# A change to a kernel

A Trainium2 kernel in Tile for eight cores. Each change is traced through the code before it is run; then its result is given, and at the end why.

## The inputs

From the reference program:

~~~python
D_MODEL = 1024
BATCH = 1
SEQ = 2048
DEPTH = 2
GRID_W = 64
CTX_LEN = 256
N_MIXERS = 2
BLK = 128
WINDOW = 128
ROPE_BASE = 10000.0
EPS = 1e-6
NEG_INF = -1e30
A_HEADS = 16
A_KV_HEADS = 4
A_GROUP = A_HEADS // A_KV_HEADS
A_HEAD_DIM = 64
A_WIDTH = A_HEADS * A_HEAD_DIM
A_KV_WIDTH = A_KV_HEADS * A_HEAD_DIM
A_IN = A_WIDTH + 2 * A_KV_WIDTH + A_WIDTH
B_HEADS = 16
B_NOPE = 64
B_ROPE = 32
B_V = 64
B_Q_RANK = 256
B_KV_RANK = 128
B_WIDTH = B_HEADS * B_V
B_IN = B_Q_RANK + B_KV_RANK + B_ROPE + B_WIDTH
kernel_name = "hybrid_swa_sink_mla_dit_prefix"
_drawn_inputs = setup_float32
def setup_float32(seed: int = 0) -> dict:
    key = jax.random.key(0)
    ks = jax.random.split(key, 24)
    f = jnp.float32
    D = D_MODEL
    def w(k, shape, fan_in):
        return jax.random.normal(k, shape, f) * fan_in ** -0.5
    def gain(k, n):
        return 1.0 + 0.02 * jax.random.normal(k, (n,), f)
    return {
        "x": jax.random.normal(ks[0], (BATCH, SEQ, D), f),
        "c": jax.random.normal(ks[1], (BATCH, D), f),
        "ctx": jax.random.normal(ks[2], (BATCH, CTX_LEN, D), f),
        "c_ctx": jax.random.normal(ks[3], (D,), f),
        "norm_g_0": gain(ks[4], D),
        "ada_w_0": w(ks[5], (D, 3 * D), D),
        "ada_b_0": 0.02 * jax.random.normal(ks[6], (3 * D,), f),
        "a_w_in_0": w(ks[7], (D, A_IN), D),
        "a_sinks_0": 0.5 * jax.random.normal(ks[8], (A_HEADS,), f),
        "a_w_o_0": w(ks[9], (A_WIDTH, D), A_WIDTH),
        "norm_g_1": gain(ks[10], D),
        "ada_w_1": w(ks[11], (D, 3 * D), D),
        "ada_b_1": 0.02 * jax.random.normal(ks[12], (3 * D,), f),
        "b_w_in_1": w(ks[13], (D, B_IN), D),
        "b_q_norm_1": gain(ks[14], B_Q_RANK),
        "b_w_uq_1": w(ks[15], (B_Q_RANK, B_HEADS * (B_NOPE + B_ROPE)), B_Q_RANK),
        "b_kv_norm_1": gain(ks[16], B_KV_RANK),
        "b_w_ukv_1": w(ks[17], (B_KV_RANK, B_HEADS * (B_NOPE + B_V)), B_KV_RANK),
        "b_w_o_1": w(ks[18], (B_WIDTH, D), B_WIDTH),
        "final_g": gain(ks[19], D),
    }
def setup_float32(seed=0):
    import zlib
    import numpy as np
    out = dict(_drawn_inputs(seed))
    spreads = {}
    factors = {'norm_g_0': 8.0,
     'ada_b_0': 3.583,
     'a_sinks_0': 8.0,
     'norm_g_1': 8.0,
     'ada_b_1': 4.819,
     'b_q_norm_1': 8.0,
     'b_kv_norm_1': 8.0,
     'final_g': 2.824}
    for name, (base, spread) in spreads.items():
        noise = np.random.default_rng([zlib.crc32(name.encode()), seed]).standard_normal(out[name].shape)
        drawn = base * np.exp(spread * noise) if base else spread * noise
        out[name] = __import__('jax').numpy.asarray(drawn.astype(out[name].dtype))
    for name, factor in factors.items():
        out[name] = (out[name] * factor).astype(out[name].dtype)
    return out
def setup_inputs():
    return {k: jnp.asarray(v).astype(jnp.bfloat16) for k, v in setup_float32(0).items()}
~~~

## The kernel

This version passes the check below. Parts that the changes do not touch are left out, as marked.

~~~python
import numpy as np
import ml_dtypes
import concourse.bass as bass
import concourse.tile as tile
from concourse import mybir
F16 = mybir.dt.float16
BF = mybir.dt.bfloat16
F32 = mybir.dt.float32
ACTF = mybir.ActivationFunctionType
ALU = mybir.AluOpType
AX = mybir.AxisListType
GROUPS = [list(range(8))]
ALL = ("core_a", "core_b", "hbm")
EPS = 1e-6
def input_shard_spec():
    return {
        "x": (None, ALL, None),
        "ctx": (None, ALL, None),
        "ada_w_0": (None, ALL),
        "ada_w_1": (None, ALL),
        "ada_b_0": (ALL,),
        "ada_b_1": (ALL,),
        "b_w_uq_1": (None, ALL),
        "b_w_ukv_1": (None, ALL),
    }
def _angles(rot_dim):
    nf = rot_dim // 4
    inv = 10000.0 ** (-np.arange(nf, dtype=np.float64) / nf)
    t = np.arange(2048)
    ar = (t // 64)[:, None] * inv
    ac = (t % 64)[:, None] * inv
    return np.concatenate([ar, ar, ac, ac], axis=-1)
def _tables():
# ... lines 34 to 43 left out
    for p in range(8):
# ... lines 45 to 49 left out
        mask[p, :, 0, 128:256] = right
        mask[p, :, 0, 256:384] = none if p == 0 else left
        mask[p, :, 1, 0:128] = left
        mask[p, :, 1, 256:384] = none if p == 7 else right
        mask[p, :, 0, 384:512] = left.T
        mask[p, :, 0, 512:640] = right.T
        mask[p, :, 1, 384:512] = none if p == 0 else left.T
        mask[p, :, 1, 512:640] = none if p == 7 else right.T
    b = _angles(32)
    cb, sb = np.cos(b), np.sin(b)
# ... lines 60 to 68 left out
def kernel(tc, ins, outs):
    nc = tc.nc
    V, A, G, T, S = nc.vector, nc.scalar, nc.gpsimd, nc.tensor, nc.sync
# ... lines 72 to 75 left out
    PSUM = bass.MemoryType.PSUM
    with (
        tc.tile_pool(name="k", bufs=1) as kp,
        tc.tile_pool(name="w", bufs=2) as wp,
        tc.tile_pool(name="ps", bufs=1, space=PSUM) as pp,
        tc.tile_pool(name="dr", bufs=1, space=bass.MemoryType.DRAM) as dp,
    ):
        A.preload_act_table_set("natural_log_exp_and_others")
        BANKS = dict(bk=6, po=1, fl=1)
        def acc(dt=F32, n=512, tag="bk"):
            return pp.tile([128, n], dt, tag=tag, name=tag, bufs=BANKS[tag])
        def rows(src):
            return src.rearrange("(r c) -> r c", c=128)
        vec = kp.tile([16, 128], BF, name="vec")
        S.dma_start(out=vec[0:8, :], in_=rows(ins["c"][0, :]))
        A.dma_start(out=vec[8:16, :], in_=rows(ins["c_ctx"][:]))
        adaw = [None, None]
        adaw[0] = kp.tile([128, 8, 384], BF, tag="s60", name="adaw0")
        S.dma_start(out=adaw[0][:], in_=ins["ada_w_0"][:, :].rearrange("(k p) c -> p k c", p=128))
        xall = kp.tile([128, 2, 1024], BF, tag="xall", name="xall")
        xc = kp.tile([32, 1024], BF, tag="xc", name="xc")
        vec2 = [kp.tile([n, 128], BF, name=f"vec2{i}") for i, n in enumerate((11, 14))]
# ... lines 98 to 105 left out
        A.dma_start(out=xall[:], in_=ins["x"][0].rearrange("(t p) d -> p t d", p=128))
        A.dma_start(out=xc[:], in_=ins["ctx"][0])
        id32 = kp.tile([128, 128], F32, name="id32")
        G.memset(id32[:], 1.0)
        G.affine_select(out=id32[:], in_=id32[:], pattern=[[-1, 128]], compare_op=ALU.is_equal, fill=0.0, base=0, channel_multiplier=1)
        idbf = kp.tile([128, 128], BF, name="idbf")
        G.tensor_copy(idbf[:], id32[:])
        id16 = kp.tile([128, 128], F16, name="id16")
        G.tensor_copy(id16[:], id32[:])
        pair = kp.tile([128, 128], F32, name="pair")
        G.tensor_copy(pair[:, 0:64], id32[:, 0:64])
        G.tensor_tensor(out=pair[:, 0:64], in0=pair[:, 0:64], in1=id32[:, 64:128], op=ALU.add)
        G.tensor_copy(pair[:, 64:128], pair[:, 0:64])
        ehot = kp.tile([128, 128], F16, name="ehot")
# ... lines 120 to 122 left out
        epst = kp.tile([128, 1], F32, name="epst")
        V.memset(epst[:], EPS)
        ones = kp.tile([128, 128], BF, name="ones")
        V.memset(ones[:], 1.0)
        ss = kp.tile([128, 3], F32, name="ss")
        V.memset(ss[:], 1.0)
        rs = kp.tile([128, 3], F32, name="rs")
        vecT = kp.tile([128, 25], F32, name="vecT")
        def vec_part(i):
            c0, n = ((0, 11), (11, 14))[i]
            vps2 = acc(BF, 1024, "po")
            T.transpose(vps2[:, 0:n], vec2[i][:], idbf[0:n, 0:n])
            V.tensor_copy(vecT[:, c0:c0 + n], vps2[:, 0:n])
        ada = kp.tile([128, 2, 2, 24], F32, name="ada")
        modA = kp.tile([128, 2, 2, 8], F32, name="modA")
        am = [kp.tile([128, 3, 2], F32, name=f"am{l}") for l in range(2)]
        def ada_mm(l):
            ps_ = acc(tag="fl")
            for t in range(3):
                for k in range(8):
                    T.matmul(ps_[:, t * 4:t * 4 + 4], lhsT=adaw[l][:, k, t * 128:(t + 1) * 128],
                             rhs=scT[:, k].rearrange("p a b -> p (a b)"), start=k == 0, stop=k == 7)
            p4 = ps_[:, 0:12].rearrange("p (t a b) -> p t a b", a=2, b=2)
            V.tensor_tensor(out=am[l][:], in0=p4[:, :, 0, :],
                            in1=vecT[:, ro[f"ada_b_{l}"]:ro[f"ada_b_{l}"] + 3].unsqueeze(2).to_broadcast([128, 3, 2]), op=ALU.add)
            V.tensor_tensor(out=am[l][:], in0=p4[:, :, 1, :], in1=am[l][:], op=ALU.add)
        def ada_ex(l):
            aG = kp.tile([128, 8, 6], F32, name=f"aG{l}")
            with tc.collective(replica_groups=GROUPS, shared_outs=[aG[:]], sems=1) as cc:
                inc = cc.remote_dma_broadcast_einops(aG[:], am[l][:].rearrange("p a b -> p (a b)"), remote_sem=cc.sems[0],
                                                     repeat="R p f -> S p R f")
                cc.wait_inc(cc.sems[0], inc, acquire=[aG[:]])
            V.tensor_copy(ada[:, l].rearrange("p c (s t) -> p s t c", t=3), aG[:].rearrange("p s (t c) -> p s t c", t=3))
            gT = vecT[:, ro[f"norm_g_{l}"]:ro[f"norm_g_{l}"] + 8].unsqueeze(1).to_broadcast([128, 2, 8])
            V.scalar_tensor_tensor(modA[:, l], ada[:, l, :, 8:16], 1.0, gT, ALU.add, ALU.mult)
        with tc.manual_schedule(engines={mybir.EngineType.Activation, mybir.EngineType.DVE}):
            vps = acc(BF, 1024, "po")
            T.transpose(vps[:, 0:16], vec[:], idbf[0:16, 0:16])
            cT = kp.tile([128, 16], F32, name="cT")
            V.tensor_copy(cT[:], vps[:, 0:16])
            se = kp.tile([128, 16], F32, name="se")
            A.activation(se[:], cT[:], ACTF.Exp, scale=-1.0)
            V.tensor_scalar(se[:], se[:], 1.0, None, ALU.add)
            V.reciprocal(se[:], se[:])
            V.tensor_mul(se[:], se[:], cT[:])
            scT = kp.tile([128, 8, 2, 2], F16, name="scT")
# ... lines 169 to 174 left out
            wkv = kp.tile([128, 8, 512], BF, tag="s8", name="wkv")
            V.tensor_copy(wkv[:, 0:8, 0:1], am[0][:, 0, 0:1].unsqueeze(1).to_broadcast([128, 8, 1]))
            junk = wp.tile([128, 1024], BF, tag="junk", name="junk")
            A.activation(junk[:], xall[:, 0, :], ACTF.Square, scale=1.0 / 32, accum_out=ss[:, 0:1])
            junk = wp.tile([128, 1024], BF, tag="junk", name="junk")
            V.tensor_tensor_reduce(out=junk[:], in0=xall[:, 1, :], in1=xall[:, 1, :], scale=1.0 / 1024, scalar=0.0,
                                   op0=ALU.mult, op1=ALU.add, accum_out=ss[:, 1:2])
            junk = wp.tile([128, 1024], BF, tag="junk", name="junk")
            A.activation(junk[:32], xc[:], ACTF.Square, scale=1.0 / 32, accum_out=ss[:32, 2:3])
            A.activation(rs[:], ss[:], ACTF.Ln, bias=epst[:])
            A.activation(rs[:], rs[:], ACTF.Exp, scale=-0.5)
        ada_ex(0)
        win = ins["a_w_in_0"][:, :].rearrange("(k p) c -> p k c", p=128)
        for hf in range(4):
            S.dma_start(out=wkv[:, hf * 2:hf * 2 + 2, :], in_=win[:, hf * 2:hf * 2 + 2, 1024:1536])
        wq = wp.tile([128, 8, 1024], BF, tag="wbig", name="wq", bufs=3)
# ... lines 191 to 197 left out
        dg = [kp.tile([128, 2, 128], F16, name=f"dg{i}") for i in range(3)]
# ... lines 199 to 202 left out
        hi = kp.tile([128, 8, 288], F16, tag="hlat", name="hi")
        lo = kp.tile([128, 8, 288], F16, tag="lo", name="lo")
# ... lines 205 to 208 left out
        uc = kp.tile([128, 8, 32], F32, tag="rb", name="uc")
        V.tensor_tensor(out=uc[:], in0=pyc[:, 0:256].rearrange("p (k c) -> p k c", k=8),
                        in1=modA[:, 0, 1, :].unsqueeze(2).to_broadcast([128, 8, 32]), op=ALU.mult)
        G.tensor_tensor(out=uc[:], in0=uc[:], in1=ada[:, 0, 1, 0:8].unsqueeze(2).to_broadcast([128, 8, 32]), op=ALU.add)
        G.tensor_copy(hi[:, :, 256:288], uc[:])
        G.tensor_tensor(out=lo[:, :, 256:288], in0=uc[:], in1=hi[:, :, 256:288], op=ALU.subtract)
        for kk in range(4):
# ... lines 216 to 222 left out
            for d in range(2):
                k = 2 * kk + d
                u_ = wp.tile([128, 256], F32, tag="sile", name="u", bufs=3)
                y_ = py_[:, d * 256:d * 256 + 256]
                if d == 0:
                    V.tensor_scalar(u_[:], y_, modA[:, 0, 0, k:k + 1], ada[:, 0, 0, k:k + 1], ALU.mult, ALU.add)
                    A.copy(hi[:, k, 0:256], u_[:])
                    G.tensor_tensor(out=lo[:, k, 0:256], in0=u_[:], in1=hi[:, k, 0:256], op=ALU.subtract)
                else:
                    A.activation(u_[:], y_, ACTF.Identity, scale=modA[:, 0, 0, k:k + 1], bias=ada[:, 0, 0, k:k + 1])
                    V.tensor_copy(hi[:, k, 0:256], u_[:])
                    V.tensor_tensor(out=lo[:, k, 0:256], in0=u_[:], in1=hi[:, k, 0:256], op=ALU.subtract)
        taba = kp.tile([128, 2, 256], F32, name="taba")
        sinkr = kp.tile([128, 16], BF, name="sinkr")
        sinkq = kp.tile([128, 2, 2], BF, name="sinkq")
        mask1 = kp.tile([128, 2, 640], BF, tag="m1", name="mask1")
        wg = wp.tile([128, 8, 1024], BF, tag="wbig", name="wg", bufs=3)
# ... lines 240 to 253 left out
        sinkb = kp.tile([128, 2, 4, 2], F32, name="sinkb")
        G.tensor_copy(sinkb[:].rearrange("p a i g -> p a g i"), sinkr[:].rearrange("p (a g i) -> p a g i", a=2, g=2))
        sinkqf = kp.tile([128, 2, 2], F32, name="sinkqf")
        G.tensor_copy(sinkqf[:], sinkq[:])
        shuf = [(i + 16) % 32 for i in range(32)]
        H = [slice(0, 64), slice(64, 128)]
        vA = kp.tile([128, 6, 4, 65], F16, name="vA")
# ... lines 261 to 263 left out
        for k in range(8):
            for t in range(2):
                for hl_, src in enumerate((hi, lo)):
                    T.matmul(pk[t][:, 0:288], lhsT=wkv[:, k, t * 128:(t + 1) * 128], rhs=src[:, k, :],
                             start=k == 0 and hl_ == 0, stop=k == 7 and hl_ == 1)
        for k in range(8):
            for b in range(2):
                T.matmul(pv_[:, b * 256:b * 256 + 256], lhsT=hi[:, k, b * 128:(b + 1) * 128], rhs=wkv[:, k, 256:512],
                         start=k == 0 and b == 0, stop=k == 7 and b == 1, skip_group_check=True)
        for k in range(8):
            T.matmul(pvc[0:32, 0:256], lhsT=hi[:, k, 256:288], rhs=wkv[:, k, 256:512], start=k == 0, stop=k == 7)
        vc = kp.tile([32, 256], F16, name="vc")
        A.copy(vc[:], pvc[0:32, 0:256])
        def rope(dst_hi, dst_lo, s_, f_):
            t1 = wp.tile([128, 2, 256], F32, tag="t1", name="t1")
            t2 = wp.tile([128, 2, 256], F32, tag="t2", name="t2")
            V.stream_shuffle(t2[:], f_[:], shuf)
            G.tensor_tensor(out=t1[:], in0=f_[:], in1=taba[:, 0, :].unsqueeze(1).to_broadcast([128, 2, 256]), op=ALU.mult)
            V.tensor_tensor(out=t2[:], in0=t2[:], in1=taba[:, 1, :].unsqueeze(1).to_broadcast([128, 2, 256]), op=ALU.mult)
            V.tensor_tensor(out=s_[:, :, 0:256], in0=t1[:], in1=t2[:], op=ALU.add)
            A.copy(dst_hi, s_[:])
            V.tensor_tensor(out=dst_lo, in0=s_[:], in1=dst_hi, op=ALU.subtract)
        KN = kp.tile([128, 2, 2, 288], F16, name="KN")
        kf = wp.tile([128, 2, 256], F32, tag="kf", name="kf")
        ks = wp.tile([128, 2, 288], F32, tag="ksum", name="ksum")
        for t in range(2):
            A.copy(kf[:, t, :], pk[t][:, 0:256])
            A.copy(ks[:, t, 256:288], pk[t][:, 256:288])
        vown = kp.tile([128, 2, 256], F16, name="vown")
        rope(KN[:, :, 0, :], KN[:, :, 1, :], ks, kf)
        A.copy(vown[:], pv_[:].rearrange("p (b c) -> p b c", b=2))
        KC = kp.tile([128, 2, 2, 32], F16, name="KC")
        G.tensor_copy(KC[:], KN[:, :, :, 256:288])
        G.tensor_copy(vA[:, 2:4, :, 0:64], vown[:].rearrange("p b (h d) -> p b h d", d=64))
        KG = kp.tile([128, 8, 128], F16, tag="s2", name="KG")
        vcd = dp.tile([8, 32, 256], F16, name="vcd")
        kxd = dp.tile([8, 128, 1152], F16, name="kxd")
        vxd = dp.tile([8, 128, 512], F16, name="vxd")
# ... lines 302 to 309 left out
        KX = kp.tile([128, 4, 256], F16, name="KX")
# ... lines 311 to 314 left out
        KH = kp.tile([128, 4, 256], F16, tag="s2b", name="KH")
# ... lines 316 to 321 left out
        QN = kp.tile([128, 8, 2, 288], F16, tag="QN", name="QN")
        QC = kp.tile([128, 2, 2, 128], F16, name="QC")
        def heads(t):
            return [t // 4 * 8 + t % 4, t // 4 * 8 + 4 + t % 4]
        nzs = [kp.tile([128, 2, 128], F16, name=f"nz{i}") for i in range(2)]
# ... lines 327 to 329 left out
        def pass1c(t):
            mc_ = wp.tile([128, 2, 2], F32, tag="mxc", name="mxc", bufs=3)
            st_["mxc", t] = mc_
            st_["mx", t] = wp.tile([128, 2, 2], F32, tag="mx", name="mx", bufs=3)
            s1 = [acc(), acc()]
            for qb in range(2):
                for hf in range(2):
                    T.matmul(s1[hf][:, qb * 256:qb * 256 + 256], lhsT=QN[H[hf], t, 0, qb * 128:(qb + 1) * 128], rhs=KX[H[hf], t // 4 * 2, :],
                             start=qb == 0, stop=qb == 1, skip_group_check=True)
            for hf in range(2):
                V.reduce_max(out=mc_[:, hf, :], in_=s1[hf][:].rearrange("p (q c) -> p q c", q=2), axis=AX.X)
            V.tensor_tensor(out=mc_[:], in0=mc_[:], in1=sinkb[:, t // 4, t % 4, :].unsqueeze(2).to_broadcast([128, 2, 2]), op=ALU.max)
        def pass1(t, qb):
            mx = st_["mx", t]
            s1 = [acc(), acc()]
            for part in range(2):
                for hf in range(2):
                    q_ = QN[H[hf], t, 0, qb * 128:(qb + 1) * 128]
                    if part == 0:
                        T.matmul(s1[hf][:, 0:256], lhsT=q_, rhs=KN[H[hf], t // 4, 0, 0:256], start=True, stop=False, skip_group_check=True)
                    else:
                        T.matmul(s1[hf][:, 256:384], lhsT=q_, rhs=KH[H[hf], t // 4 * 2, qb * 128:qb * 128 + 128], start=False, stop=True,
                                 skip_group_check=True)
            for hf in range(2):
                junk = wp.tile([128, 640], BF, tag="junk", name="junk")
                V.tensor_tensor_reduce(out=junk[:, 0:384], in0=s1[hf][:, 0:384], in1=mask1[:, qb, 0:384], scale=1.0,
                                       scalar=st_["mxc", t][:, hf, qb:qb + 1], op0=ALU.add, op1=ALU.max,
                                       accum_out=mx[:, hf, qb:qb + 1])
        def fin1(t):
# ... lines 359 to 362 left out
            es = wp.tile([128, 2, 2], F32, tag="es", name="es", bufs=3)
            V.tensor_tensor(out=es[:], in0=nzv, in1=sinkb[:, t // 4, t % 4, :].unsqueeze(2).to_broadcast([128, 2, 2]), op=ALU.add)
            A.activation(es[:], es[:], ACTF.Exp)
            st_["es", t] = es
            pm = acc()
            for qb in range(2):
                T.matmul(pm[:, qb * 128:(qb + 1) * 128], lhsT=nz[:, qb, :], rhs=id16[:], start=True, stop=True)
            MN = wp.tile([128, 256], F16, tag="MN", name="MN")
            A.copy(MN[:], pm[:, 0:256])
            st_["MN", t] = MN
        for tp in range(4):
            qf = wp.tile([128, 2, 256], F32, tag="kf", name="qf")
            s_ = wp.tile([128, 2, 288], F32, tag="ksum", name="qsum")
            for d in range(2):
                pq = acc()
                hs = heads(2 * tp + d)
                for k in range(8):
                    for hl_, src in enumerate((hi, lo)):
                        for hf in range(2):
                            T.matmul(pq[H[hf], 0:288], lhsT=wq[:, k, hs[hf] * 64:hs[hf] * 64 + 64], rhs=src[:, k, :],
                                     start=k == 0 and hl_ == 0, stop=k == 7 and hl_ == 1)
                A.mul(qf[:, d, :], pq[:, 0:256], 0.125)
                A.mul(s_[:, d, 256:288], pq[:, 256:288], 0.125)
# ... lines 386 to 388 left out
        adaw[1] = kp.tile([128, 8, 384], BF, tag="s60", name="adaw1")
        V.tensor_copy(adaw[1][:, 0, 0:1], KH[:, 0, 0:1])
        S.dma_start(out=adaw[1][:], in_=ins["ada_w_1"][:, :].rearrange("(k p) c -> p k c", p=128))
        woa = wp.tile([128, 8, 1024], BF, tag="wbig", name="woa", bufs=3)
# ... lines 393 to 399 left out
        wlat = kp.tile([128, 8, 416], BF, name="wlat")
        V.tensor_copy(wlat[:, 0, 0:1], QN[:, 6, 0, 0:1])
        S.dma_start(out=wlat[:], in_=winb[:, :, 0:416])
        wgb = wp.tile([128, 8, 1024], BF, tag="wbig", name="wgb", bufs=3)
        for hf in range(2):
            S.dma_start(out=wgb[:, :, hf * 512:(hf + 1) * 512], in_=winb[:, :, 416 + hf * 512:928 + hf * 512])
        silT = kp.tile([128, 8, 288], F16, tag="silT", name="silT")
        def silu_tile(dst, src, shape):
            x_ = wp.tile([128] + shape, F32, tag="ksum", name="silx")
            e_ = wp.tile([128] + shape, F32, tag="sile", name="sile", bufs=3)
            V.tensor_scalar(x_[:], src, -43.0, None, ALU.max)
            A.activation(e_[:], x_[:], ACTF.Exp, scale=-1.0)
            A.activation(e_[:], e_[:], ACTF.Ln, bias=1.0)
            A.activation(e_[:], e_[:], ACTF.Exp, scale=-1.0)
            G.tensor_tensor(out=dst, in0=x_[:], in1=e_[:], op=ALU.mult)
        def gate_a(t):
            pg = acc(tag="fl")
            hs = heads(t)
            for k in range(8):
                for hf in range(2):
                    T.matmul(pg[H[hf], 0:288], lhsT=wg[:, k, hs[hf] * 64:hs[hf] * 64 + 64], rhs=hi[:, k, :], start=k == 0, stop=k == 7)
            silu_tile(silT[:, t, :], pg[:, 0:288], [288])
        tabk = kp.tile([128, 2, 2, 32], F16, name="tabk")
        tabq = kp.tile([128, 2048], F16, name="tabq")
        wuq = kp.tile([128, 2, 2, 128], BF, name="wuq")
        wukv = kp.tile([128, 2, 128], BF, name="wukv")
        fgb = kp.tile([128, 512], BF, name="fgb")
# ... lines 427 to 441 left out
        xT = kp.tile([128, 8, 288], BF, tag="s46", name="xT")
        def make_xT():
            for k0, nk in [(0, 3), (3, 3), (6, 2)]:
                pt = acc(BF, 1024)
                for i in range(3):
                    for d in range(nk):
                        n = ntok[i]
                        T.transpose(pt[:, d * 288 + colof[i]:d * 288 + colof[i] + n], srcs[i][:, (k0 + d) * 128:(k0 + d + 1) * 128], idbf[:n, :n])
                V.tensor_copy(xT[:, k0:k0 + nk, :], pt[:, 0:nk * 288].rearrange("p (d c) -> p d c", c=288))
        ogT = kp.tile([128, 8, 288], F16, tag="s45", name="ogT")
        parts = [[("d", 0, 0, 256), ("d", 128, 0, 256)], [("c", 0, 0, 256), ("c", 128, 0, 256)],
                 [("h", 0, 0, 128), ("h", 128, 128, 128)]]
        def ktile(kind, t, hf, hl_, k0):
            a = t // 4
            if kind == "d":
                return KN[H[hf], a, hl_, k0:k0 + 128]
            return (KX if kind == "c" else KH)[H[hf], a * 2 + hl_, k0:k0 + 128]
        def pass2(t, pi):
            MN = st_["MN", t]
            s2 = [acc(), acc()]
            c0 = 0
            for kind, k0, q0, w in parts[pi]:
                for st in range(4):
                    for hf in range(2):
# ... lines 466 to 468 left out
                        r_ = [QN[H[hf], t, 0, q0:q0 + w], QN[H[hf], t, 1, q0:q0 + w], QN[H[hf], t, 0, q0:q0 + w], MN[H[hf], q0:q0 + w]][st]
                        T.matmul(o_, lhsT=l_, rhs=r_, start=st == 0 and c0 == 0, stop=st == 3 and pi == 1, skip_group_check=True)
                c0 += w
            st_["s2", t, pi] = s2
        def exps(t, pi):
            s2 = st_["s2", t, pi]
            w_ = 256 if pi == 2 else 512
            if pi != 1:
                m0 = 128 if pi == 0 else 0
                for hf in range(2):
                    T.matmul(s2[hf][:, m0:m0 + 256], lhsT=idbf[:], rhs=mask1[:, pi // 2, 384:640],
                             start=False, stop=True, skip_group_check=True)
            pe = wp.tile([128, 2, 512], BF, tag="peB", name="pe", bufs=6)
            for hf in range(2):
                A.activation(pe[:, hf, 0:w_], s2[hf][:, 0:w_], ACTF.Exp)
            st_["pe", t, pi] = pe
        def pv_a(t):
# ... lines 486 to 488 left out
            for hf in range(2):
                for qb in range(2):
                    u = hf * 2 + qb
                    blocks = [(1, qb * 128, 4), (1, 256 + qb * 128, 5), (0, qb * 128, 2), (0, 256 + qb * 128, 3), (2, qb * 128, qb)]
                    for bi, (pi, c_, kb) in enumerate(blocks):
                        T.matmul(po[:, u * 65:(u + 1) * 65], lhsT=pes[pi][:, hf, c_:c_ + 128], rhs=vA[:, kb, t // 4 * 2 + hf, :],
                                 start=u == 0 and bi == 0, stop=u == 3 and bi == 4, skip_group_check=True)
            po4 = po[:, 0:260].rearrange("p (u d) -> p u d", d=65)
            den = wp.tile([128, 4], F32, tag="den", name="den")
# ... lines 498 to 500 left out
            on = wp.tile([128, 2, 2, 64], F16, tag="on", name="on")
# ... lines 502 to 504 left out
        def tr_a(t):
            on = st_["on", t]
            pt = acc(F16, 1024)
            for qb in range(2):
                T.transpose(pt[:, qb * 128:(qb + 1) * 128], on[:, qb].rearrange("p h d -> p (h d)"), id16[:])
            V.tensor_tensor(out=ogT[:, t, 0:256], in0=pt[:, 0:256], in1=silT[:, t, 0:256], op=ALU.mult)
        cst = {}
        def ctx1(a):
            s1 = [acc(), acc()]
            mc = wp.tile([128, 2], F32, tag="mc", name="mc")
# ... lines 515 to 519 left out
            nmc = wp.tile([128, 128], F16, tag="nmc", name="nmc")
# ... lines 521 to 523 left out
            ec = wp.tile([128, 2], F32, tag="ec", name="ec")
            V.tensor_tensor(out=ec[:], in0=nv, in1=sinkqf[:, a, :], op=ALU.add)
            A.activation(ec[:], ec[:], ACTF.Exp)
            cst["nmc", a], cst["ec", a] = nmc, ec
        def ctx2(a):
            nmc = cst["nmc", a]
            pm = acc()
            T.matmul(pm[:, 0:128], lhsT=nmc[:], rhs=id16[:], start=True, stop=True)
            mcz = wp.tile([128, 128], F16, tag="mcz", name="mcz")
            A.copy(mcz[:], pm[:, 0:128])
            cst["mcz", a] = mcz
        def ctx3(a):
# ... lines 536 to 544 left out
            pe = wp.tile([128, 2, 256], BF, tag="pec", name="pec", bufs=1)
            for hf in range(2):
                A.activation(pe[:, hf, 0:256], s2[hf][:, 0:256], ACTF.Exp)
            cst["pe", a] = pe
        def ctx4(a):
            pe, ec = cst["pe", a], cst["ec", a]
            po = acc()
            for hf in range(2):
                for b in range(2):
                    T.matmul(po[:, hf * 65:hf * 65 + 65], lhsT=pe[:, hf, b * 128:b * 128 + 128], rhs=vA[:, 4 + b, a * 2 + hf, :],
                             start=hf == 0 and b == 0, stop=hf == 1 and b == 1, skip_group_check=True)
            po4 = po[:, 0:130].rearrange("p (u d) -> p u d", d=65)
            dc = wp.tile([128, 2], F32, tag="dc", name="dc")
# ... lines 558 to 560 left out
            onc = wp.tile([128, 2, 64], F16, tag="onc", name="onc")
            V.tensor_tensor(out=onc[:], in0=po4[:, :, 0:64], in1=dc[:].unsqueeze(2).to_broadcast([128, 2, 64]), op=ALU.mult)
            cst["onc", a] = onc
        def ctx5(a):
            onc = cst["onc", a]
            pt = acc(F16, 1024)
            T.transpose(pt[:, 0:128], onc[:].rearrange("p h d -> p (h d)"), id16[:])
            V.tensor_tensor(out=ogT[:, 4 * a:4 * a + 4, 256:288], in0=pt[:, 0:128].rearrange("p (t c) -> p t c", t=4),
                            in1=silT[:, 4 * a:4 * a + 4, 256:288], op=ALU.mult)
        gb = kp.tile([128, 1024], BF, tag="xc", name="gb")
        def make_gb():
            for half in range(2):
                pg = acc(tag="fl")
                for k in range(4):
                    n = half * 4 + k
                    gk = wp.tile([128, 1], F16, tag="gk", name="gk")
                    V.tensor_copy(gk[:], ada[:, 1, 0, 16 + n:17 + n])
                    T.matmul(pg[:, k * 128:(k + 1) * 128], lhsT=gk[:].to_broadcast([128, 128]), rhs=id16[:], start=True, stop=True)
                A.copy(gb[:, half * 512:(half + 1) * 512], pg[:, 0:512])
        sh16 = kp.tile([128, 2, 8], F16, name="sh16")
        shW = [kp.tile([128, 416], F32, name=f"shW{i}") for i in range(2)]
        def shift_lat(c):
            c0, n = (0, 128) if c == 0 else (256, 32)
            ps_ = acc(tag="fl")
            for k in range(8):
                T.matmul(ps_[:n, c0:416], lhsT=sh16[:, c, k:k + 1].to_broadcast([128, n]), rhs=wlat[:, k, c0:416], start=k == 0, stop=k == 7)
            A.copy(shW[c][:n, c0:416], ps_[:n, c0:416])
        shg = kp.tile([128, 8], F32, name="shg")
        def shift_gate():
            ps_ = acc(tag="fl")
            for t in range(8):
                for k in range(8):
                    T.matmul(ps_[:, t:t + 1], lhsT=wgb[:, k, t * 128:(t + 1) * 128], rhs=sh16[:, 0, k:k + 1], start=k == 0, stop=k == 7)
            V.tensor_copy(shg[:], ps_[:, 0:8])
# ... lines 595 to 650 left out
        wob = wp.tile([128, 8, 1024], BF, tag="wbig", name="wob", bufs=3)
        for hf in range(2):
            S.dma_start(out=wob[:, 4 * hf:4 * hf + 4, :], in_=ins["b_w_o_1"][512 * hf:512 * hf + 512, :].rearrange("(k p) c -> p k c", p=128))
        def scale_wob(k):
            G.tensor_tensor(out=wob[:, k, :], in0=wob[:, k, :], in1=gb[:], op=ALU.mult)
        gate16 = kp.tile([128, 2, 8], F32, name="gate16")
        V.tensor_scalar(gate16[:], ada[:, 0, :, 16:24], 16.0, None, ALU.mult)
        x1T = kp.tile([128, 8, 288], F32, tag="hlat", name="x1T")
        x1b = kp.tile([128, 8, 256], BF, tag="xall", name="x1b")
        x1m = kp.tile([128, 8, 288], F16, tag="lo", name="x1m")
        sq = kp.tile([128, 8, 288], BF, name="sq")
        pys = {}
        def out_a(n, ks):
            if ks[0] == 0:
                pys[n] = acc()
            for k in ks:
                T.matmul(pys[n][:, 0:288], lhsT=woa[:, k, n * 128:(n + 1) * 128], rhs=ogT[:, k, :], start=k == 0, stop=k == 7)
        with tc.manual_schedule(engines={mybir.EngineType.PE}):
# ... lines 669 to 671 left out
            for n in range(8):
                out_a(n, [7] if n < 5 else list(range(8)))
                py = pys[n]
                V.scalar_tensor_tensor(x1T[:, n, 0:256], py[:, 0:256], gate16[:, 0, n:n + 1], xT[:, n, 0:256], ALU.mult, ALU.add)
                V.scalar_tensor_tensor(x1T[:, n, 256:288], py[:, 256:288], gate16[:, 1, n:n + 1], xT[:, n, 256:288], ALU.mult, ALU.add)
                A.activation(x1m[:, n, 0:256], x1T[:, n, 0:256], ACTF.Copy, scale=modA[:, 1, 0, n:n + 1])
                V.tensor_scalar(x1m[:, n, 256:288], x1T[:, n, 256:288], modA[:, 1, 1, n:n + 1], None, ALU.mult)
                A.activation(sq[:, n, :], x1T[:, n, :], ACTF.Square, scale=1.0 / 32)
                G.tensor_copy(x1b[:, n, :], x1T[:, n, 0:256])
            ntk = [(128, 0), (128, 0), (32, 256)]
            ms = kp.tile([128, 3], F32, name="ms")
            V.memset(ms[:], 1.0)
            rn = kp.tile([128, 3], F32, name="rn")
            latf = kp.tile([128, 3, 416], F32, name="latf")
            ss2 = kp.tile([128, 3, 2], F32, name="ss2")
            V.memset(ss2[:], 1.0)
            rl = kp.tile([128, 3, 2], F32, name="rl")
            lat = kp.tile([128, 3, 416], F16, tag="s60", name="lat")
            mine = kp.tile([128, 800], F16, tag="s2", name="mine")
            minr = kp.tile([128, 288], F16, tag="s2b", name="minr")
            plat = {}
            def latents(i):
                n, c0 = ntk[i]
                pl = acc()
                for k in range(8):
                    T.matmul(pl[:n, c0:416], lhsT=x1m[:, k, i * 128:i * 128 + n], rhs=wlat[:, k, c0:416], start=k == 0, stop=k == 7)
                plat[i] = pl
            latents(2)
            pms = acc()
            for i in range(3):
                n = ntk[i][0]
                for k in range(8):
                    T.matmul(pms[:n, i:i + 1], lhsT=sq[:, k, i * 128:i * 128 + n], rhs=ones[:, 0:1], start=k == 0, stop=k == 7)
            V.tensor_copy(ms[:, 0:2], pms[:, 0:2])
            V.tensor_copy(ms[:32, 2:3], pms[:32, 2:3])
            A.activation(rn[:], ms[:], ACTF.Ln, bias=epst[:])
            A.activation(rn[:], rn[:], ACTF.Exp, scale=-0.5)
            latents(0)
            latents(1)
            pss = acc(tag="po")
            for k in range(8):
                T.matmul(pss[:, 0:256], lhsT=ones[:], rhs=sq[:, k, 0:256], start=k == 0, stop=k == 7)
            rb = kp.tile([128, 256], F32, tag="rb", name="rb")
            A.activation(rb[:], pss[:, 0:256], ACTF.Ln, bias=epst[:])
            A.activation(rb[:], rb[:], ACTF.Exp, scale=-0.5)
            sil1 = kp.tile([128, 8, 256], BF, tag="silT", name="sil1")
            xg = kp.tile([128, 8, 256], F32, tag="hlat", name="xg")
            def gate_b(t, tag):
                pg = acc(tag=tag)
                for k in range(8):
                    T.matmul(pg[:, 0:256], lhsT=wgb[:, k, t * 128:(t + 1) * 128], rhs=x1m[:, k, 0:256], start=k == 0, stop=k == 7)
                V.tensor_tensor(out=xg[:, t, :], in0=pg[:, 0:256], in1=rb[:], op=ALU.mult)
                V.tensor_scalar(xg[:, t, :], xg[:, t, :], shg[:, t:t + 1], -43.0, ALU.add, ALU.max)
            neg1 = kp.tile([128, 9], F32, name="neg1")
            V.memset(neg1[:, 8:9], -1.0)
            def silu_b(t, after):
                e_ = wp.tile([128, 256], F32, tag="sile", name="sile", bufs=3)
                A.copy(neg1[:, t:t + 1], after)
                A.copy(neg1[:, t:t + 1], neg1[:, 8:9])
                A.activation(e_[:], xg[:, t, :], ACTF.Exp, scale=neg1[:, t:t + 1])
                A.activation(e_[:], e_[:], ACTF.Ln, bias=1.0)
                A.activation(e_[:], e_[:], ACTF.Exp, scale=-1.0)
                G.tensor_tensor(out=sil1[:, t, :], in0=xg[:, t, :], in1=e_[:], op=ALU.mult)
            pkc, pkr = acc(F16, 1024), acc(F16, 1024)
            pcq = acc(F16, 1024)
            gate_b(0, "fl")
            for i in (2, 0, 1):
                n, c0 = ntk[i]
                V.scalar_tensor_tensor(latf[:n, i, c0:416], plat[i][:n, c0:416], rn[:n, i:i + 1], shW[i // 2][:n, c0:416], ALU.mult, ALU.add)
                junk = wp.tile([128, 1024], BF, tag="junk", name="junk")
                if i < 2:
                    A.activation(junk[:n, 0:256], latf[:n, i, 0:256], ACTF.Square, scale=1.0 / 16, accum_out=ss2[:n, i, 0:1])
                A.activation(junk[:n, 256:384], latf[:n, i, 256:384], ACTF.Square, scale=float(128 ** -0.5), accum_out=ss2[:n, i, 1:2])
                A.activation(rl[:, i], ss2[:, i], ACTF.Ln, bias=epst[:])
                A.activation(rl[:, i], rl[:, i], ACTF.Exp, scale=-0.5)
                if i < 2:
                    r1 = wp.tile([128, 32], F32, tag="r1", name="r1")
                    r2 = wp.tile([128, 32], F32, tag="r2", name="r2")
                    G.tensor_tensor(out=r1[:], in0=latf[:, i, 384:416], in1=tabk[:, i, 0, :], op=ALU.mult)
                    src4 = latf[:, i, 384:416].rearrange("p (a b c) -> p a b c", a=2, b=2)
                    tb4 = tabk[:, i, 1, :].rearrange("p (a b c) -> p a b c", a=2, b=2)
                    r24 = r2[:].rearrange("p (a b c) -> p a b c", a=2, b=2)
                    for b in range(2):
                        G.tensor_tensor(out=r24[:, :, b, :], in0=src4[:, :, 1 - b, :], in1=tb4[:, :, b, :], op=ALU.mult)
                    G.tensor_tensor(out=lat[:, i, 384:416], in0=r1[:], in1=r2[:], op=ALU.add)
                else:
                    G.tensor_copy(lat[:n, i, 384:416], latf[:n, i, 384:416])
                V.tensor_scalar(lat[:n, i, 256:384], latf[:n, i, 256:384], rl[:n, i, 1:2], None, ALU.mult)
                if i < 2:
                    V.tensor_scalar(lat[:n, i, 0:256], latf[:n, i, 0:256], rl[:n, i, 0:1], None, ALU.mult)
                T.transpose(pkc[:, i * 128:i * 128 + n], lat[:n, i, 256:384], id16[:n, :n])
                T.transpose(pkr[64:96, i * 128:i * 128 + n], lat[:n, i, 384:416], id16[:n, :n])
                if i < 2:
                    for k in range(2):
                        T.transpose(pcq[:, k * 256 + i * 128:k * 256 + i * 128 + 128], lat[:, i, k * 128:(k + 1) * 128], id16[:])
                gate_b(*{2: (1, "po"), 0: (2, "fl"), 1: (3, "po")}[i])
        mq = mine[:, 288:800].rearrange("p (c k t) -> p k c t", c=4, k=2)
        for k in range(2):
            V.tensor_scalar(mq[:, k], pcq[:, k * 256:(k + 1) * 256].rearrange("p (c t) -> p c t", c=4),
                            vecT[:, ro["b_q_norm_1"] + k:ro["b_q_norm_1"] + k + 1], None, ALU.mult)
        V.tensor_scalar(mine[:, 0:288], pkc[:, 0:288], vecT[:, ro["b_kv_norm_1"]:ro["b_kv_norm_1"] + 1], None, ALU.mult)
        A.copy(minr[64:96, :], pkr[64:96, 0:288])
        kvG = kp.tile([128, 8, 288], F16, tag="s45", name="kvG")
        cqG = kp.tile([128, 4096], F16, tag="s8", name="cqG")
        cqG0 = cqG[:, 0:1024].rearrange("p (s f) -> p s f", s=8)
        cqG1 = cqG[:, 1024:4096].rearrange("p (s f) -> p s f", s=8)
        kBt = kp.tile([128, 2, 8, 288], F16, tag="QN", name="kB")
        kB = [kBt[:, h] for h in range(2)]
        with tc.collective(replica_groups=GROUPS, shared_outs=[kvG[:], cqG0, cqG1, kBt[64:96, 0], kBt[64:96, 1]], sems=4) as cc:
            def send(dst, src, sm):
                return cc.remote_dma_broadcast_einops(dst, src, remote_sem=sm, repeat="R p f -> S p R f")
# ... lines 783 to 790 left out
        for t in range(4, 8):
            gate_b(t, "po" if t % 2 else "fl")
        for k in range(2):
            for a in range(2):
                G.tensor_scalar(wuq[:, k, :, 96 + a * 16:104 + a * 16], wuq[:, k, :, 72 + a * 16:80 + a * 16], -1.0, None, ALU.mult)
                G.tensor_copy(wuq[:, k, :, 104 + a * 16:112 + a * 16], wuq[:, k, :, 64 + a * 16:72 + a * 16])
        kvf = kvG[:].rearrange("p s t -> p (s t)")
        kf = [kB[h].rearrange("p s t -> p (s t)") for h in range(2)]
        vB = kp.tile([128, 18, 2, 65], BF, tag="s46", name="vB")
        V.memset(vB[:, :, :, 64:65], 1.0)
        for h in range(2):
            G.memset(kf[h][96:97, :], 1.0)
        scB = float(96.0 ** -0.5)
        qB = {}
        def make_q(c, h, tag="bk", eng=G):
            q_ = wp.tile([128, 512], F16, tag="qB", name="qB", bufs=4)
            pq = acc(tag=tag)
            for k in range(2):
                T.matmul(pq[:], lhsT=wuq[:, k, h, :], rhs=cqG0[:, :, k * 64:k * 64 + 64] if c == 0 else cqG1[:, :, c * 128 - 128 + k * 64:c * 128 - 64 + k * 64], start=k == 0, stop=k == 1)
            A.mul(q_[:], pq[:], scB)
            tq = tabq[:].rearrange("p (s t) -> p s t", s=8)
            qv = q_[:].rearrange("p (s t) -> p s t", s=8)
            r1 = wp.tile([128, 8, 64], F16, tag="t1", name="qr1")
            eng.tensor_tensor(out=r1[64:96], in0=qv[64:96], in1=tq[64:96, :, c * 64:(c + 1) * 64], op=ALU.mult)
            r2 = wp.tile([128, 8, 64], F16, tag="t2", name="qr2")
# ... lines 816 to 819 left out
        for g in range(5):
            c0, w = g * 512, 512 if g < 4 else 256
            pk = acc()
            pks.append((pk, c0, w))
# ... lines 824 to 826 left out
        for g, (pk, c0, w) in enumerate(pks):
            if g in (0, 2):
                V.tensor_copy(kf[0][0:64, c0:c0 + w], pk[0:64, 0:w])
            else:
                A.copy(kf[0][0:64, c0:c0 + w], pk[0:64, 0:w])
        for g, (pk, c0, w) in enumerate(pks):
            A.copy(kf[1][0:64, c0:c0 + w], pk[64:128, 0:w])
        make_q(0, 1)
        for g in range(5):
            nb = 4 if g < 4 else 2
            pv = acc()
            for b in range(nb):
                T.matmul(pv[:, b * 128:(b + 1) * 128], lhsT=kvf[:, (g * 4 + b) * 128:(g * 4 + b + 1) * 128], rhs=wukv[:, :, 64:128],
                         start=True, stop=True)
            A.copy(vB[:, g * 4:g * 4 + nb, :, 0:64], pv[:, 0:nb * 128].rearrange("p (b h d) -> p b h d", h=2, d=64))
        units = [(c, h) for c in range(4) for h in range(2)]
        groups = [list(range(4 * g, min(18, 4 * g + 4))) for g in range(5)]
        blocks = [(ui, qb) for ui in range(8) for qb in range(4)]
        pieces = [(blk, g) for blk in blocks for g in range(5)]
        mxs, nms = {}, {}
        nmz = [kp.tile([128, 128], F16, name=f"nmz{i}") for i in range(3)]
        for z in nmz:
            G.memset(z[:], 0.0)
        def pass1_piece(i):
            (ui, qb), g = pieces[i]
            c, h = units[ui]
            if g == 0:
                mxs[ui, qb] = wp.tile([128, 5], F32, tag="mxB", name="mxB", bufs=3)
            mxt = mxs[ui, qb]
            c0, w = g * 512, 512 if g < 4 else 256
            s1 = acc()
            T.matmul(s1[:, 0:w], lhsT=qB[c, h][0:96, qb * 128:(qb + 1) * 128], rhs=kf[h][0:96, c0:c0 + w], start=True, stop=True)
            V.reduce_max(out=mxt[:, g:g + 1], in_=s1[:, 0:w], axis=AX.X)
            if g == 4:
                nms[ui, qb] = nmz[(ui * 4 + qb) % 3]
                V.tensor_reduce(out=nms[ui, qb][:, 96:97], in_=mxt[:], axis=AX.X, op=ALU.max, negate=True)
        def pass1_fin(ui, qb):
            pm = acc()
            T.matmul(pm[:, 0:128], lhsT=nms[ui, qb][:], rhs=id16[:], start=True, stop=True)
            A.copy(qB[units[ui]][96:97, qb * 128:(qb + 1) * 128], pm[96:97, 0:128])
        fin_state = {}
        oAs = {}
        def final_send(c):
            oT = wp.tile([128, 512], BF, tag="kf", name="oTB")
            pt = acc(BF, 1024)
            for qb in range(4):
                T.transpose(pt[:, qb * 128:(qb + 1) * 128], fin_state[c][:, qb].rearrange("p h d -> p (h d)"), idbf[:])
            V.tensor_copy(oT[:], pt[:, 0:512])
            oA = wp.tile([128, 8, 64], BF, tag="oA", name="oA")
            with tc.collective(replica_groups=GROUPS, shared_outs=[oA[:]], sems=1) as cc:
                i0 = cc.remote_dma_broadcast_einops(oA[:], oT[:].rearrange("p (s t) -> p s t", s=8), remote_sem=cc.sems[0],
                                                    rearrange="R p S f -> S p R f")
                cc.wait_inc(cc.sems[0], i0, acquire=[oA[:]])
            oAs[c] = oA
        fch = {}
        def final_x1(c):
            py = acc(tag="fl")
            fch[c] = py
            for hf in range(2):
                for q4 in range(4):
                    T.matmul(py[hf * 64:(hf + 1) * 64, q4 * 128:(q4 + 1) * 128], lhsT=x1b[:, hf * 4 + q4, c * 64:(c + 1) * 64], rhs=idbf[:],
                             start=q4 == 0, stop=False, skip_group_check=True)
        def final_og(c):
            og = wp.tile([128, 8, 64], BF, tag="ksum", name="ogB")
            V.tensor_tensor(out=og[:], in0=oAs[c][:], in1=sil1[:, :, c * 64:(c + 1) * 64], op=ALU.mult)
            fch["og", c] = og
        def final_mm(c, k):
            py = fch[c]
            for hf in range(2):
                T.matmul(py[hf * 64:(hf + 1) * 64, :], lhsT=fch["og", c][:, k, :], rhs=wob[:, k, hf * 512:(hf + 1) * 512],
                         start=False, stop=k == 7, skip_group_check=True)
        def final_sq(c):
            junk = wp.tile([128, 1024], BF, tag="junk", name="junk")
            sf = wp.tile([128, 1], F32, tag="sf", name="sf")
            A.activation(junk[:, 0:512], fch[c][:], ACTF.Square, scale=1.0 / 32, accum_out=sf[:])
            fch["sf", c] = sf
        def final_out(c):
            py = fch[c][:]
            pf = acc()
            T.matmul(pf[:, 0:1], lhsT=pair[:], rhs=fch["sf", c][:], start=True, stop=True)
            rf = wp.tile([128, 1], F32, tag="rf", name="rf")
            A.activation(rf[:], pf[:, 0:1], ACTF.Ln, bias=epst[:])
            A.activation(rf[:], rf[:], ACTF.Exp, scale=-0.5)
            of = wp.tile([128, 512], BF, tag="junk", name="of")
            V.scalar_tensor_tensor(of[:], py, rf[:], fgb[:], ALU.mult, ALU.mult)
            oall = kp.tile([128, 8, 512], BF, tag="hlat", name="oall")
            cut = [slice(0, 64), slice(64, 128)]
            with tc.collective(replica_groups=GROUPS, shared_outs=[oall[q] for q in cut], sems=2) as cc:
                n_ = [cc.remote_dma_broadcast_einops(oall[q], of[q], remote_sem=sm, repeat="R p f -> S p R f") for q, sm in zip(cut, cc.sems)]
                for q, sm, i0 in zip(cut, cc.sems, n_):
                    cc.wait_inc(sm, i0, acquire=[oall[q]])
            ov = out[0].rearrange("(s c t) (f d) -> c f t s d", c=4, t=64, f=2)
            for hf in range(2):
                S.dma_start(out=ov[c, hf], in_=oall[hf * 64:(hf + 1) * 64])
        def finish(ui):
            c, h = units[ui]
            po = pos.pop(ui)
            if h == 0:
                fin_state[c] = wp.tile([128, 4, 2, 64], BF, tag="onB", name="onB")
            po4 = po[:, 0:260].rearrange("p (u d) -> p u d", d=65)
            den = wp.tile([128, 4], F32, tag="den", name="den")
            V.reciprocal(den[:].unsqueeze(2), po4[:, :, 64:65])
            V.tensor_tensor(out=fin_state[c][:, :, h, :], in0=po4[:, :, 0:64], in1=den[:].unsqueeze(2).to_broadcast([128, 4, 64]), op=ALU.mult)
        pos = {}
        pend = []
        def step_pv():
            ui, qb, g, pe = pend.pop(0)
            if (qb, g) == (0, 0):
                pos[ui] = acc(tag="po")
            for j, kb in enumerate(groups[g]):
                T.matmul(pos[ui][:, qb * 65:(qb + 1) * 65], lhsT=pe[:, j * 128:(j + 1) * 128], rhs=vB[:, kb, units[ui][1], :],
                         start=kb == 0 and qb == 0, stop=kb == 17 and qb == 3, skip_group_check=True)
            if (qb, g) == (3, 4):
                finish(ui)
        LEAD, FIRST = 11, 7
        SILU_AT = [(0, 8), (0, 14), (0, 19), (1, 2), (1, 9), (1, 15), (2, 2), (2, 7)]
        done = [FIRST]
        with tc.manual_schedule(engines={mybir.EngineType.PE}):
            for i in range(FIRST):
                pass1_piece(i)
            pass1_fin(0, 0)
            for ui, (c, h) in enumerate(units):
                for kb in range(20):
                    qb, g = kb // 5, kb % 5
                    s2 = acc()
                    w = len(groups[g]) * 128
                    for j, k_ in enumerate(groups[g]):
                        T.matmul(s2[:, j * 128:(j + 1) * 128], lhsT=kf[h][0:97, k_ * 128:(k_ + 1) * 128], rhs=qB[c, h][0:97, qb * 128:(qb + 1) * 128],
                                 start=True, stop=True)
                    pe = wp.tile([128, 512], BF, tag="peB", name="peB", bufs=6)
                    A.activation(pe[:, 0:w], s2[:, 0:w], ACTF.Exp)
                    step = ui * 20 + kb
                    for _ in range(2):
                        if done[0] < min(160, step + LEAD + 1):
                            pass1_piece(done[0])
                            done[0] += 1
                    if g == 2:
                        nb = ui * 4 + qb + 1
                        if nb < 32:
                            pass1_fin(*blocks[nb])
                    if kb == (1 if h == 0 else 4) and ui + 2 < 8:
                        make_q(*units[ui + 2])
                    if kb < 3 or kb > 4:
                        for _ in range(2 if kb in (5, 6) else 1):
                            if len(pend) >= 3:
                                step_pv()
                    pend.append((ui, qb, g, pe))
                    if (ui, kb) in SILU_AT:
                        silu_b(SILU_AT.index((ui, kb)), nms[ui, qb][:, 96:97])
                    if ui == 0 and kb % 3 == 0:
                        scale_wob(kb // 3)
                    if ui == 1 and kb == 7:
                        scale_wob(7)
                    if h == 0 and ui > 0:
                        if kb == 5:
                            final_send(c - 1)
                        if kb == 14:
                            final_og(c - 1)
                        if kb == 17:
                            final_x1(c - 1)
                            for k in range(8):
                                final_mm(c - 1, k)
                    if h == 1 and ui > 1:
                        if kb == 0:
                            final_sq(c - 1)
                        if kb == 2:
                            final_out(c - 1)
            while pend:
                step_pv()
        final_x1(3)
        final_send(3)
        final_og(3)
        for k in range(8):
            final_mm(3, k)
        final_sq(3)
        final_out(3)
~~~

## The check

Each version is built for the chip and then run in the instruction-level simulator with its race detector on. The run must end, and the outputs must be finite and agree with the reference within bounds. A version can fail by a data race, a semaphore race, a deadlock, NaN or inf, wrong values, a read of memory that it has not written, or a refusal by the build. The simulator fills memory that was never written with NaN and refuses most reads of bytes that still belong to an earlier tile. Tile gives a tile its slot at its first write; tiles of one tag take their slots in the order in which the code first writes them, while other ready work may be reordered; a deadlock over slots is found when the kernel is built. The race detector takes semaphore waits and drains, with what follows from them, as order. Queue order serves between TensorE's matmuls and transposes, except in the row-tile case below; on another engine it does not order a compute instruction's write after an earlier compute instruction's read, whatever the distance. It also counts as data races, when nothing orders them, two engines on one PSUM bank and 32-partition quadrant, reads included; two matmuls from different row tiles of one tiling mode into one bank and quadrant; and two Pool instructions in which different Q7 cores both read or both write the same 16 partitions, the cores being counted from each operand's start partition. A wait on an engine's compute instruction covers its earlier compute instructions. Most reads of SBUF or PSUM bytes last written under another tensor's name are refused, padding included.

## Change 1, to the kernel above

~~~diff
--- before.py
+++ after.py
@@ -724,14 +724,19 @@
                 V.tensor_scalar(xg[:, t, :], xg[:, t, :], shg[:, t:t + 1], -43.0, ALU.add, ALU.max)
             neg1 = kp.tile([128, 9], F32, name="neg1")
             V.memset(neg1[:, 8:9], -1.0)
-            def silu_b(t, after):
-                e_ = wp.tile([128, 256], F32, tag="sile", name="sile", bufs=3)
-                A.copy(neg1[:, t:t + 1], after)
-                A.copy(neg1[:, t:t + 1], neg1[:, 8:9])
-                A.activation(e_[:], xg[:, t, :], ACTF.Exp, scale=neg1[:, t:t + 1])
-                A.activation(e_[:], e_[:], ACTF.Ln, bias=1.0)
-                A.activation(e_[:], e_[:], ACTF.Exp, scale=-1.0)
-                G.tensor_tensor(out=sil1[:, t, :], in0=xg[:, t, :], in1=e_[:], op=ALU.mult)
+            sb_ = {}
+            def silu_b(c, stage, after):
+                xv = xg[:, :, c * 64:(c + 1) * 64]
+                if stage == 0:
+                    sb_[c] = wp.tile([128, 8, 64], F32, tag="kf", name="sileb")
+                    A.copy(neg1[:, c:c + 1], after)
+                    A.copy(neg1[:, c:c + 1], neg1[:, 8:9])
+                    A.activation(sb_[c][:], xv, ACTF.Exp, scale=neg1[:, c:c + 1])
+                elif stage == 1:
+                    A.activation(sb_[c][:], sb_[c][:], ACTF.Ln, bias=1.0)
+                else:
+                    A.activation(sb_[c][:], sb_[c][:], ACTF.Exp, scale=-1.0)
+                    G.tensor_tensor(out=sil1[:, :, c * 64:(c + 1) * 64], in0=xv, in1=sb_[c][:], op=ALU.mult)
             pkc, pkr = acc(F16, 1024), acc(F16, 1024)
             pcq = acc(F16, 1024)
             gate_b(0, "fl")
@@ -939,7 +944,6 @@
             if (qb, g) == (3, 4):
                 finish(ui)
         LEAD, FIRST = 11, 7
-        SILU_AT = [(0, 8), (0, 14), (0, 19), (1, 2), (1, 9), (1, 15), (2, 2), (2, 7)]
         done = [FIRST]
         with tc.manual_schedule(engines={mybir.EngineType.PE}):
             for i in range(FIRST):
@@ -971,8 +975,8 @@
                             if len(pend) >= 3:
                                 step_pv()
                     pend.append((ui, qb, g, pe))
-                    if (ui, kb) in SILU_AT:
-                        silu_b(SILU_AT.index((ui, kb)), nms[ui, qb][:, 96:97])
+                    if h == 0 and kb in (8, 12, 16):
+                        silu_b(c, kb // 4 - 2, nms[ui, qb][:, 96:97])
                     if ui == 0 and kb % 3 == 0:
                         scale_wob(kb // 3)
                     if ui == 1 and kb == 7:
~~~

### Trace

1. The diff, hunk by hunk.
 - Hunk 1 replaces `silu_b(t, after)`, which ran per 256-token feature row `t`, with `silu_b(c, stage, after)`, which runs per 64-token column chunk `c` in three stages. The temporary moves from tag "sile" ([128,256] F32, bufs=3) to tag "kf" in `wp` ([128,8,64] F32, default bufs=2). Buffers touched are `xg` (tag "hlat"), `neg1` columns 0..3 and 8, and `sil1` (tag "silT").
 - Hunk 2 removes `SILU_AT`.
 - Hunk 3 calls a stage at `h == 0 and kb in (8, 12, 16)`, that is at ui 0, 2, 4 and 6.

2. Indices and shapes. `kb // 4 - 2` gives 0, 1, 2 for kb 8, 12, 16. With h == 0 the units 0, 2, 4, 6 give c = 0, 1, 2, 3, so chunks 0:64, 64:128, 128:192 and 192:256 cover all of `sil1` and `xg` once. `sb_[c]` is created in stage 0 and used in stages 1 and 2 with the same c. `xv` is [128,8,64], as are `sb_[c]` and the output. `neg1[:, c:c+1]` is an F32 per-partition scale, which ACTIVATE accepts. The Pool multiply has all operands in SBUF. All of this is legal.

3. Is `nms[ui, qb]` present at each call? `FIRST` is 7 and each step adds up to two pieces until `step + 12`. At ui 0: step 0 gives 9, steps 1, 2 and 3 give 11, 13 and 15, then one per step, so step 8 gives 20. Block (0,1) ends at piece 9, so `nms[0,1]` exists. At kb 16, qb is 3, whose block ends at piece 19, also done. At ui 6, kb 8 (step 128), pieces up to 139 are traced; block 25 ends at piece 129. No missing key. Each `nmz` column was written by the reduction under its own name.

4. Tag "kf". `sileb` is 8*64*4 = 2048 bytes, equal to the first `kf` tile's 2*256*4, so the slot does not grow. The code's write order is sileb0 (ui 0, kb 8), oTB0 (ui 2, kb 5), sileb1 (ui 2, kb 8), oTB1 (ui 4, kb 5), sileb2, oTB2, sileb3, oTB3. Does sileb1 hold up on oTB0? sileb0 ends with the multiply traced at ui 0, kb 16, so its slot is available. oTB1 needs oTB0 sent or sileb1 finished, both traced at ui 2. This tag by itself gives no cycle.

5. Is `sil1` written before it is read? `final_og(c - 1)` at ui 2, kb 14 reads chunk 0, written by the stage 2 traced at ui 0, kb 16. At ui 4 it reads chunk 1, traced at ui 2, kb 16. At ui 6 it reads chunk 2, traced at ui 4, kb 16. The closing `final_og(3)` reads chunk 3, traced at ui 6, kb 16. Each write precedes its read in the trace, and Tile draws the dependency.

6. Is `xg` complete before chunk 0 reads all eight rows? `gate_b(0)` to `gate_b(3)` are traced in the latents part and `for t in range(4, 8): gate_b(...)` follows, all before the unit loop. The reads are covered.

7. Lifetime of `xg`. It is `kp.tile([128, 8, 256], F32, tag="hlat", name="xg")`, and `kp` has bufs=1, so the tag has one slot. Its later user is `oall = kp.tile([128, 8, 512], BF, tag="hlat", name="oall")` in `final_out(c)`. The first call is at h == 1, ui > 1, kb == 2: ui 3, c = 1, hence `final_out(0)`.
 Before the change, the last read of `xg` was at `(2, 7)`, ahead of ui 3. After it, the reads run on to ui 4 (c = 2) and ui 6 (c = 3, kb 8 and kb 16). The release depends on all accessors of the tile, so `oall` of `final_out(0)` cannot have the slot until the Pool multiply traced at ui 6, kb 16 is done.

8. Does that wait form a cycle, or can other work go round it? The chain from ui 6 backwards: stage 0 for c = 3 copies `after` = `nms[6,1]`, which is block 25, so it needs the pass1 matmuls of pieces 125 to 129. PE order is fixed by `tc.manual_schedule(engines={mybir.EngineType.PE})`. Steady state traces one piece per step, piece i at step i - 11, so piece 129 is at step 118 (ui 5, kb 18). That is behind step 97 (ui 4, kb 17), where PE runs `final_x1(1)` and `final_mm(1, k)`.

9. What does step 97 on PE need? `final_mm(1, k)` reads `fch["og", 1]`, made from `oAs[1]`, the output of the collective in `final_send(1)`, traced at ui 4, kb 5. That collective follows the one in `final_out(0)` (ui 3, kb 2) in the program. If collectives are issued in program order, the cycle is closed: the send of `oall` waits for the release of `xg`, the release waits for `silu_b(3, ...)`, that waits for `nms[6,1]`, that waits for PE past step 97, step 97 waits for `oA` of `final_send(1)`, and that waits behind the send of `oall`.

10. Could the ordering be escaped if collectives may overtake one another? Local data give `final_send(1)` no dependency on `oall`: its `oT`, `pt` and `oA` are other tags. Tag "fl" is freed by `final_out(0)`'s `of` write, which does not need `oall`. Tag "junk" (two slots): `of` of chunk 0 stays until its send; the junk of `final_sq(1)` and then `of` of chunk 1 use the other slot; the junk of `final_sq(2)` comes at ui 7, after ui 6. So a scheduler free to move `final_send(1)` and `final_send(2)` ahead of the blocked send would reach the release. The remaining question is therefore the order among collectives. The Trainium skill does not say whether collectives keep program order. The printed structure has a single collective processor in Tile's clock, with peers on eight cores that must agree on each exchange.

11. Remaining places. `neg1` columns 0..3 are each written twice by ACT before their use as scale, with Tile's semaphores between. Tag "sile" merely loses its last users. PSUM is untouched by the new lines. Wrong values are not suggested: the formula x / (1 + exp(-x)) is unchanged, and the lower clamp at -43 still stands in `gate_b`.

12. Weighing. The arithmetic, shapes and initial writes close. One fault remains: the lifetime of `xg` now crosses three first-writes of its one-slot successor, `oall` for chunks 0, 1 and 2. With collectives kept in program order this is a certain cycle, to be found at build; only a scheduler that lets later collectives overtake gives a pass. The forecast is a deadlock over the "hlat" slot, with some weight left for a pass by reordering.

Verdict before the run: it deadlocks (chance of passing: 22 in 100).

### Result

The version deadlocked.

~~~text
concourse.bass_interp.DeadlockException: Deadlock detected!
Tile oall_3918 (needed by I-3919, InstRemoteDMABroadcastHostgenTriggerAnt from kernel.py::919) is waiting for a slot of tag 'hlat' of pool 'k' (bufs=1); all of that tag's slots are held by xg_2626.
If the tiles on a line above must be live at the same time, raise bufs= for their tag or give some of them another tag.
Core 0, ins I-3921, InstRemoteDMABroadcastHostgenTriggerAnt from kernel.py::920 deadlocked waiting for instruction I-3919, InstRemoteDMABroadcastHostgenTriggerAnt from kernel.py::919 to complete in instruction I-3921
Core 0, ins I-3922, InstRemoteDMABroadcastHostgenTriggerAnt from kernel.py::920 deadlocked waiting for instruction I-3919, InstRemoteDMABroadcastHostgenTriggerAnt from kernel.py::919 to complete in instruction I-3922
Core 0, ins I-3922, InstRemoteDMABroadcastHostgenTriggerAnt from kernel.py::920 deadlocked waiting for instruction I-3921, InstRemoteDMABroadcastHostgenTriggerAnt from kernel.py::920 to start in instruction I-3922
Core 0, ins I-3923, InstRemoteWaitInc from kernel.py::922 deadlocked waiting for instruction I-3921, InstRemoteDMABroadcastHostgenTriggerAnt from kernel.py::920 to complete in instruction I-3923
Core 0, ins I-3923, InstRemoteWaitInc from kernel.py::922 deadlocked waiting for instruction I-3922, InstRemoteDMABroadcastHostgenTriggerAnt from kernel.py::920 to start in instruction I-3923
Core 0, ins I-3923, InstRemoteWaitInc from kernel.py::922 deadlocked waiting for instruction I-3919, InstRemoteDMABroadcastHostgenTriggerAnt from kernel.py::919 to start in instruction I-3923
Core 0, ins I-3924, InstRemoteWaitInc from kernel.py::922 deadlocked waiting for instruction I-3923, InstRemoteWaitInc from kernel.py::922 to start in instruction I-3924
Core 0, ins I-3924, InstRemoteWaitInc from kernel.py::922 
~~~

## Trying a fix

Steps 7 to 9 found it: oall_3918 is the chunk 0 tile, refused its first write I-3919 while xg_2626 holds the one 'hlat' slot (bufs=1) for later silu_b reads. The cut message's other waits follow from I-3919. The tile oall needs another slot; 'wbig' has two spent ones.

~~~diff
--- before.py
+++ after.py
@@ -915,5 +915,5 @@
             of = wp.tile([128, 512], BF, tag="junk", name="of")
             V.scalar_tensor_tensor(of[:], py, rf[:], fgb[:], ALU.mult, ALU.mult)
-            oall = kp.tile([128, 8, 512], BF, tag="hlat", name="oall")
+            oall = wp.tile([128, 8, 512], BF, tag="wbig", name="oall", bufs=3)
             cut = [slice(0, 64), slice(64, 128)]
             with tc.collective(replica_groups=GROUPS, shared_outs=[oall[q] for q in cut], sems=2) as cc:
~~~

woa is last read by out_a and wgb by gate_b, both traced before the unit loop, so oall has two of the three 'wbig' slots while wob keeps one. Its 8192 bytes fit the 16384 of a slot, so no space is added. xg may then keep 'hlat' to the end. What remains is a left-out 'wbig' user, or an order fault between the silu_b stages and the sends over 'kf' that this deadlock hid; both look unlikely. Chance of passing: 86 in 100.

The patched version passed the check.

The run confirms that with `oall` on tag "wbig" the build no longer deadlocks and the simulated outputs pass; the patched version was not run on a chip. It cures the fault for the check and keeps all of the change. No later fault showed. That no left-out line puts another live tile on "wbig" stays a guess about those lines, though the pass speaks for it.

## Why change 1 failed

The deciding rule is that a tile's slot is released only after every accessor of the tile, and with `bufs=1` the next tile of the tag cannot be written before that. It comes from the code's tags, the message and Tile's release rule. Before the change these lines were protected because the last reads of `xg` were traced at `(2, 7)`, ahead of the first `final_out(0)` at ui 3, kb 2.

On a chip. The build stops while the instructions are being ordered, so no program exists and nothing reaches a chip.

The trace in hindsight. The forecast was right, and step 7 decided it. Recounted: the reads of chunk 3 at ui 6, the first `oall` at ui 3, piece 129 at step 118 and `final_mm(1, k)` at step 97 all hold. One count in step 12 is false: the life of `xg` crosses two first writes of `oall`, not three. Those of chunks 0 and 1 are traced at ui 3 and ui 5, but that of chunk 2 is traced at ui 7, kb 2, after the last read of `xg` at ui 6, kb 16. The forecast does not turn on it, since the first of them is enough. The result settles the doubt of steps 10 and 12 so far that no reordering rescued the build. That the order of collectives closed the cycle, as step 9 supposed, is likely but not shown, since the printed message stays within one collective. The patched version passed with only the pool, tag and `bufs` of `oall` changed, so the shared slot was a necessary part of the fault, whichever link closed the cycle.

To carry over. When a change moves the last read of a tile later, look up the next tile of its tag and compare that tile's first write with the new last read, counting `bufs`. Where the successor is written by a collective, follow the work that may have to come after that collective, later collectives included, and see whether the moved read needs any of it.
